# A change to a kernel

A Trainium2 kernel in Tile for eight cores. Each change is traced through the code before it is run; then its result is given, and at the end why.

## The inputs

From the reference program:

~~~python
D_MODEL = 1024
BATCH = 1
SEQ = 1024
DEPTH = 1
SSM_D_INNER = D_MODEL
SSM_HEAD_DIM = 64
SSM_HEADS = SSM_D_INNER // SSM_HEAD_DIM
SSM_GROUPS = 4
SSM_STATE = 128
SSM_CONV = 4
SSM_CHUNK = 128
SSM_CONV_DIM = SSM_D_INNER + 2 * SSM_GROUPS * SSM_STATE
ATT_D = D_MODEL
ATT_HEAD_DIM = 64
ATT_HEADS = ATT_D // ATT_HEAD_DIM
ATT_BLOCK = 128
RMS_EPS = 1e-6
IN_SPLITS = (SSM_D_INNER, SSM_CONV_DIM, SSM_HEADS, ATT_D, ATT_D, ATT_D, ATT_HEADS, ATT_D, D_MODEL, D_MODEL)
IN_COLS = SSM_D_INNER + SSM_CONV_DIM + SSM_HEADS + 4 * ATT_D + ATT_HEADS + 2 * D_MODEL
kernel_name = 'hybrid_ssd_fox_gated_merge'
_drawn_inputs = setup_float32
def setup_float32(seed: int = 0) -> dict:
    key = jax.random.key(0)
    ks = jax.random.split(key, 16)
    f32 = jnp.float32
    nl = DEPTH
    nrm = jax.random.normal
    x = nrm(ks[0], (BATCH, SEQ, D_MODEL), f32)
    pre_norm_g = 1.0 + 0.05 * nrm(ks[1], (nl, D_MODEL), f32)
    w_in = nrm(ks[2], (nl, D_MODEL, IN_COLS), f32) * D_MODEL ** -0.5
    conv_w = nrm(ks[3], (nl, SSM_CONV, SSM_CONV_DIM), f32) * SSM_CONV ** -0.5
    conv_b = 0.02 * nrm(ks[4], (nl, SSM_CONV_DIM), f32)
    dt0 = jnp.exp(jax.random.uniform(ks[5], (nl, SSM_HEADS), f32, minval=math.log(1e-3), maxval=math.log(1e-1)))
    dt_bias = dt0 + jnp.log(-jnp.expm1(-dt0))
    a_log = jnp.log(jax.random.uniform(ks[6], (nl, SSM_HEADS), f32, minval=1.0, maxval=16.0))
    d_skip = 1.0 + 0.1 * nrm(ks[7], (nl, SSM_HEADS), f32)
    ssm_norm_g = 1.0 + 0.05 * nrm(ks[8], (nl, SSM_D_INNER), f32)
    fgate_b = jax.random.uniform(ks[9], (nl, ATT_HEADS), f32, minval=1.0, maxval=4.0)
    w_branch_ssm = nrm(ks[10], (nl, SSM_D_INNER, D_MODEL), f32) * SSM_D_INNER ** -0.5
    w_branch_att = nrm(ks[11], (nl, ATT_D, D_MODEL), f32) * ATT_D ** -0.5
    w_out = nrm(ks[12], (nl, D_MODEL, D_MODEL), f32) * D_MODEL ** -0.5
    post_norm_g = 1.0 + 0.05 * nrm(ks[13], (nl, D_MODEL), f32)
    return {'x': x, 'pre_norm_g': pre_norm_g, 'w_in': w_in, 'conv_w': conv_w, 'conv_b': conv_b,
            'dt_bias': dt_bias, 'a_log': a_log, 'd_skip': d_skip, 'ssm_norm_g': ssm_norm_g,
            'fgate_b': fgate_b, 'w_branch_ssm': w_branch_ssm, 'w_branch_att': w_branch_att,
            'w_out': w_out, 'post_norm_g': post_norm_g}
def setup_float32(seed=0):
    import zlib
    import numpy as np
    out = dict(_drawn_inputs(seed))
    spreads = {}
    factors = {'conv_b': 2.977}
    for name, (base, spread) in spreads.items():
        noise = np.random.default_rng([zlib.crc32(name.encode()), seed]).standard_normal(out[name].shape)
        drawn = base * np.exp(spread * noise) if base else spread * noise
        out[name] = __import__('jax').numpy.asarray(drawn.astype(out[name].dtype))
    for name, factor in factors.items():
        out[name] = (out[name] * factor).astype(out[name].dtype)
    return out
def setup_inputs():
    return {k: jnp.asarray(v).astype(jnp.bfloat16) for k, v in setup_float32(0).items()}
~~~

## The kernel

This version passes the check below.

~~~python
from contextlib import ExitStack
import concourse.bass as bass
import concourse.tile as tile
from concourse import mybir
from concourse.libnrt import PhysicalAddress
from concourse.replica_groups import get_dma_mask_from_physical, logical_to_physical_core_id
F32 = mybir.dt.float32
BF = mybir.dt.bfloat16
ACT = mybir.ActivationFunctionType
ALU = mybir.AluOpType
AX = mybir.AxisListType
T = 1024
KT = 8
EPS = 1e-6
O_Z, O_XS, O_B, O_C, O_DT = 0, 1024, 2048, 2560, 3072
O_Q, O_K, O_V, O_F, O_ZA, O_GS, O_GA = 3088, 4112, 5136, 6160, 6176, 7200, 8224
def input_shard_spec():
    c8 = ("core_a", "core_b", "hbm")
    return {
        "dt_bias": (None, c8),
        "a_log": (None, c8),
        "d_skip": (None, c8),
        "fgate_b": (None, c8),
    }
class Ordered:
    def __init__(self, tc, engine):
        self._tc, self._engine = tc, engine
    def __getattr__(self, name):
        call = getattr(self._engine, name)
        def issue(*args, **kwargs):
            return self._tc.keep_in_program_order(call(*args, **kwargs))
        return issue
def kernel(tc: tile.TileContext, ins: dict, outs: list) -> None:
    nc = tc.nc
    pe, dve, act, pool, sp = (Ordered(tc, e) for e in (nc.tensor, nc.vector, nc.scalar, nc.gpsimd, nc.sync))
    win, out, x2 = ins["w_in"][0], outs[0], ins["x"][0]
    pid = nc.partition_id()
    grp = pid // 2
    bc = (pid % 2) * 512 + grp * 128
    groups = [list(range(8))]
    with (
        tc.sbuf_pool(name="sb", bufs=1) as sb,
        tc.psum_pool(name="ps", bufs=1) as ps,
        ExitStack() as exchanges,
    ):
        _n = [0]
        def S(shape, dt=BF, tag=None, bufs=1):
            _n[0] += 1
            return sb.tile(shape, dt, name=f"t{_n[0]}", tag=tag or f"t{_n[0]}", bufs=bufs)
        def P(tag, shape, dt):
            _n[0] += 1
            return ps.tile(list(shape), dt, name=f"p{_n[0]}", tag=tag, bufs=2)
        def P1(shape=(128, 512), dt=F32):
            return P("b1", shape, dt)
        def PM(shape=(128, 512), dt=F32):
            return P("mm", shape, dt)
        def P2(shape=(128, 1024), dt=F32):
            return P("b2", shape, dt)
        def load_cols(off, n, idx, width=None, tag=None):
            t = S([128, KT, width or n], tag=tag)
            sp.dma_start(out=t[:, :, 0:n], in_=win[:, bass.ds(idx * n + off, n)].rearrange("(k p) c -> p k c", p=128))
            return t
        xb = [S([128, 1024], BF, tag=f"pk{b}", bufs=2) for b in range(8)]
        rows_g = S([8, 128])
        rows = S([18, 128])
        act.dma_start(out=rows_g[:], in_=ins["pre_norm_g"][0].rearrange("(k p) -> k p", p=128))
        for b in range(8):
            sp.dma_start(out=xb[b][:], in_=x2[b * 128:(b + 1) * 128, :])
        wv = S([128, KT, 132])
        hp = S([128, 6])
        for i, off in enumerate((O_DT, O_F)):
            sp.dma_start(out=wv[:, :, 128 + 2 * i:130 + 2 * i], in_=win[:, bass.ds(pid * 2 + off, 2)].rearrange("(k p) c -> p k c", p=128))
        sp.dma_start(out=wv[:, :, 0:128], in_=win[:, bass.ds(pid * 128 + O_V, 128)].rearrange("(k p) c -> p k c", p=128))
        w_q = load_cols(O_Q, 128, pid, tag="w_q")
        for i, nm_ in enumerate(("dt_bias", "fgate_b", "a_log")):
            sp.dma_start(out=hp[:, 2 * i:2 * i + 2], in_=ins[nm_][0:1, :].to_broadcast([128, 2]))
        sp.dma_start(out=rows[0:8, :], in_=ins["ssm_norm_g"][0].rearrange("(k p) -> k p", p=128))
        for i, cols in enumerate((bass.ds(pid * 128, 128), bass.ds(bc + 1024, 128))):
            sp.dma_start(out=rows[8 + 4 * i:12 + 4 * i, :], in_=ins["conv_w"][0][:, cols])
            sp.dma_start(out=rows[16 + i:17 + i, :], in_=ins["conv_b"][0:1, cols])
        w_k = load_cols(O_K, 128, pid, tag="w_k")
        dsk16 = S([128, 1])
        for h in range(2):
            sp.dma_start(out=dsk16[h * 64:(h + 1) * 64, :], in_=ins["d_skip"][0:1, h:h + 1].to_broadcast([64, 1]))
        w_bc = S([128, KT, 128], tag="w_B")
        sp.dma_start(out=w_bc[:], in_=win[:, bass.ds(bc + O_B, 128)].rearrange("(k p) c -> p k c", p=128))
        w_xs = load_cols(O_XS, 128, pid, tag="w_xs")
        w_z = load_cols(O_Z, 128, pid, tag="w_z")
        w_za = load_cols(O_ZA, 128, pid, tag="w_za")
        w_g = S([128, KT, 2048], tag="w_g")
        for k in range(0, KT, 2):
            sp.dma_start(out=w_g[:, k:k + 2, :], in_=win[k * 128:(k + 2) * 128, O_GS:O_GS + 2048].rearrange("(k p) c -> p k c", p=128))
        w_bs = S([128, KT, 1024], tag="w_bs")
        w_ba = S([128, KT, 1024])
        for t, nm_ in ((w_bs, "w_branch_ssm"), (w_ba, "w_branch_att")):
            for k in range(0, KT, 4):
                sp.dma_start(out=t[:, k:k + 4, :], in_=ins[nm_][0][k * 128:(k + 4) * 128, :].rearrange("(k p) c -> p k c", p=128))
        x_own = [[S([128, 256]) for _ in range(2)] for _ in range(2)]
        pg_b = S([128, 256])
        for j in range(4):
            js = slice(j * 32, (j + 1) * 32)
            for c in range(2):
                for i in range(2):
                    sp.dma_start(out=x_own[c][i][js, :], in_=x2[bass.ds(pid * 64 + c * 512 + i * 32, 32), j * 256:(j + 1) * 256])
            sp.dma_start(out=pg_b[js, :], in_=ins["post_norm_g"][0:1, j * 256:(j + 1) * 256].to_broadcast([32, 256]))
        ident = S([128, 128])
        tri = S([128, 128])
        mask_qk = S([128, 128])
        mask_kq = S([128, 128])
        for t in (ident, tri, mask_qk, mask_kq):
            dve.memset(t[:], 0.0)
        pool.affine_select(out=ident[:], in_=ident[:], compare_op=ALU.not_equal, fill=1.0, base=0, pattern=[[-1, 128]], channel_multiplier=1)
        warm_w = S([128, 512])
        dve.memset(warm_w[:], 0.0)
        nhalf = S([128, 8], F32)
        dve.memset(nhalf[:], -0.5)
        warm = S([128, 1], F32)
        dve.memset(warm[:], 0.0)
        act.activation(warm[:], warm[:], ACT.Sqrt)
        eps = S([128, 2], F32)
        dve.memset(eps[:, 0:1], EPS)
        dve.memset(eps[:, 1:2], 4 * EPS)
        ones = S([128, 128])
        dve.memset(ones[:], 1.0)
        vx = S([128, 8, 2, 65])
        dve.memset(vx[:, :, :, 64], 1.0)
        lfc = [S([128, 2, 9, 2], F32) for _ in range(2)]
        for t in lfc:
            dve.memset(t[:, 1, 0, :], 0.0)
        csr = S([128, 128])
        dve.memset(csr[:], 0.0)
        nfs = S([128, 2, 8, 4])
        dve.memset(nfs[:, :, :, 3], 1.0)
        nm = [S([128, 8, 4]) for _ in range(2)]
        for h in range(2):
            dve.memset(nm[h][:, :, 0:3], 1.0)
        raws = [S([128, 3 + T], tag=f"raw{i}") for i in range(2)]
        for r_ in raws:
            dve.memset(r_[:, 0:3], 0.0)
        QA = [S([128, T]) for _ in range(2)]
        KA = [S([128, T]) for _ in range(2)]
        ys_r = S([128, 8, 128])
        ya_r = [S([128, 8, 64]) for _ in range(2)]
        BC = S([128, 2, T])
        cc = exchanges.enter_context(tc.collective(replica_groups=groups, shared_outs=[BC[:], ys_r[:], ya_r[0][:], ya_r[1][:]], sems=4))
        pw = PM()
        def warm_up(n):
            for _ in range(n):
                pe.matmul(pw[:], lhsT=warm_w[:, 0:128], rhs=warm_w[:], start=True, stop=True)
        warm_up(11)
        hT = S([128, KT, T], tag="hT")
        ssx = S([128, 8], F32)
        rsx = S([128, 8], F32)
        junk_a = S([128, 1024], tag="junk")
        junk_v = S([128, 1024], tag="yt")
        smalls = S([128, 32], F32)
        def sq_a(b):
            act.activation(junk_a[:], xb[b][:], ACT.Square, accum_out=ssx[:, b:b + 1])
        def sq_v(b):
            dve.scalar_tensor_tensor(out=junk_v[:], in0=xb[b][:], scalar=1.0, in1=xb[b][:], op0=ALU.mult, op1=ALU.mult, accum_out=ssx[:, b:b + 1])
        def rstd(b):
            sl = slice(b, b + 2)
            act.activation(rsx[:, sl], ssx[:, sl], ACT.Sqrt, scale=1.0 / 1024, bias=eps[:, 0:1])
            dve.reciprocal(rsx[:, sl], rsx[:, sl])
        def scale(b):
            dve.tensor_scalar(out=xb[b][:], in0=xb[b][:], scalar1=rsx[:, b:b + 1], scalar2=None, op0=ALU.mult)
        def transposes(half, k, on_act):
            pt = (P1, P2, PM)[k % 3]((128, 512), BF)
            for j in range(4):
                pe.transpose(pt[:, j * 128:(j + 1) * 128], xb[half * 4 + j][:, k * 128:(k + 1) * 128], ident[:])
            dst = hT[:, k, half * 512:(half + 1) * 512]
            if on_act:
                act.activation(dst, pt[:], ACT.Copy, scale=smalls[:, k:k + 1])
            else:
                dve.tensor_scalar(out=dst, in0=pt[:], scalar1=smalls[:, k:k + 1], scalar2=None, op0=ALU.mult)
        u = S([128, 8, 4], F32)
        def vproj(b):
            pv = (PM if b % 2 else P1)()
            for k in range(KT):
                pe.matmul(pv[:, 0:132], lhsT=hT[:, k, b * 128:(b + 1) * 128], rhs=wv[:, k, :], start=(k == 0), stop=(k == KT - 1))
            act.copy(vx[:, b, :, 0:64], pv[:, 0:128].rearrange("p (h d) -> p h d", h=2))
            act.copy(u[:, b, :], pv[:, 128:132])
        def proj_part(p, w, half, ks):
            for k in ks:
                pe.matmul(p[:], lhsT=w[:, k, :], rhs=hT[:, k, half * 512:(half + 1) * 512], start=(k == 0), stop=(k == KT - 1))
        def proj(w, half):
            p = PM()
            proj_part(p, w, half, range(KT))
            return p
        def qproj(half):
            sl = slice(half * 512, (half + 1) * 512)
            p = proj(w_q, half)
            act.activation(QA[0][0:64, sl], p[0:64, :], ACT.Copy, scale=0.125)
            dve.tensor_scalar(out=QA[1][0:64, sl], in0=p[64:128, :], scalar1=0.125, scalar2=None, op0=ALU.mult)
        def k_evac(p, half):
            sl = slice(half * 512, (half + 1) * 512)
            act.copy(KA[0][0:64, sl], p[0:64, :])
            act.copy(KA[1][0:64, sl], p[64:128, :])
        sq_a(0)
        sq_v(1)
        sq_a(2)
        sq_v(3)
        rstd(0)
        psm = P1()
        pe.matmul(psm[:, 0:8], lhsT=rows_g[:], rhs=ident[0:8, 0:8], start=True, stop=True)
        act.copy(smalls[:, 0:8], psm[:, 0:8])
        warm_up(3)
        scale(0)
        rstd(2)
        sq_a(4)
        sq_a(5)
        for b in range(1, 4):
            scale(b)
        for k in range(8):
            transposes(0, k, k in (0, 3, 6))
        sq_a(6)
        sq_v(7)
        rstd(4)
        rstd(6)
        scale(4)
        scale(5)
        for b in range(4):
            vproj(b)
        act.activation(warm[:], warm[:], ACT.Exp)
        scale(6)
        scale(7)
        pool.affine_select(out=tri[:], in_=tri[:], compare_op=ALU.is_gt, fill=1.0, base=0, pattern=[[-1, 128]], channel_multiplier=1)
        for h in range(2):
            pool.memset(QA[h][64:67, :], 1.0)
        pool.affine_select(out=mask_qk[:], in_=mask_qk[:], compare_op=ALU.is_ge, fill=-1e30, base=0, pattern=[[-1, 128]], channel_multiplier=1)
        pool.affine_select(out=mask_kq[:], in_=mask_kq[:], compare_op=ALU.is_ge, fill=-1e30, base=0, pattern=[[1, 128]], channel_multiplier=-1)
        qproj(0)
        for k in range(4):
            transposes(1, k, k in (0, 3))
        pk0 = PM()
        proj_part(pk0, w_k, 0, range(4))
        for k in range(4, 8):
            transposes(1, k, k in (4, 6))
        psm = PM()
        pe.matmul(psm[:, 0:18], lhsT=rows[:], rhs=ident[0:18, 0:18], start=True, stop=True)
        for b in range(4, 8):
            vproj(b)
        dve.tensor_copy(smalls[:, 8:26], psm[:, 0:18])
        dg = S([128, 8, 128])
        for i in (4, 5, 6, 7, 0, 1, 2, 3):
            pool.tensor_scalar(out=dg[:, i, :], in0=ident[:], scalar1=smalls[:, 16 + i:17 + i], scalar2=None, op0=ALU.mult)
        quarter = S([128, 32], F32)
        dve.tensor_reduce(out=quarter[:], in_=ident[:].rearrange("p (g t) -> p t g", t=32), op=ALU.add, axis=AX.X)
        sel = S([128, 16])
        dve.tensor_tensor(out=sel[:], in0=ident[:, 0:16], in1=ident[:, 32:48], op=ALU.add)
        dve.tensor_tensor(out=sel[:], in0=sel[:], in1=ident[:, 64:80], op=ALU.add)
        same_t = S([128, 128], F32)
        pool.tensor_copy(same_t[:].rearrange("p (g t) -> p g t", t=32), quarter[:].unsqueeze(1).to_broadcast([128, 4, 32]))
        dsk = S([128, 1], F32)
        pool.tensor_copy(dsk[:], dsk16[:])
        dve.tensor_tensor(out=u[:], in0=u[:], in1=hp[:, 0:4].unsqueeze(1).to_broadcast([128, 8, 4]), op=ALU.add)
        ua = S([128, 32], F32)
        uf = u[:].rearrange("p b c -> p (b c)")
        act.activation(ua[:], uf, ACT.Abs)
        act.activation(ua[:], ua[:], ACT.Exp, scale=-1.0)
        aexp = S([128, 2], F32)
        act.activation(aexp[:], hp[:, 4:6], ACT.Exp)
        act.activation(ua[:], ua[:], ACT.Ln, bias=1.0)
        proj_part(pk0, w_k, 0, range(4, 8))
        k_evac(pk0, 0)
        ua3 = ua[:].rearrange("p (b c) -> p b c", c=4)
        dt = S([128, 8, 2], F32)
        lf = lfc[0][:, 0, 0:8, :]
        da = S([128, 8, 2], F32)
        dve.scalar_tensor_tensor(out=dt[:], in0=u[:, :, 0:2], scalar=0.0, in1=ua3[:, :, 0:2], op0=ALU.max, op1=ALU.add)
        dve.scalar_tensor_tensor(out=lf, in0=u[:, :, 2:4], scalar=0.0, in1=ua3[:, :, 2:4], op0=ALU.min, op1=ALU.subtract)
        for h in range(2):
            dve.tensor_scalar(out=da[:, :, h], in0=dt[:, :, h], scalar1=aexp[:, h:h + 1], scalar2=-1.0, op0=ALU.mult, op1=ALU.mult)
        daf = da[:].rearrange("p b h -> p (b h)")
        dtf = dt[:].rearrange("p b h -> p (b h)")
        def split_steps(src, shape, parts):
            res = [S([128] + shape) for _ in range(parts)]
            rest = [src] + [S([128] + shape, F32)[:] for _ in range(parts - 1)]
            steps = []
            for i in range(parts):
                steps.append(lambda i=i: dve.tensor_copy(res[i][:], rest[i]))
                if i + 1 < parts:
                    steps.append(lambda i=i: dve.tensor_tensor(out=rest[i + 1], in0=rest[i], in1=res[i][:], op=ALU.subtract))
            return res, steps
        def prefix_steps():
            steps = [lambda: dve.tensor_copy(lfc[1][:, 1, 1:9, :], lfc[0][:, 0, 0:8, :])]
            cur = 1
            for d in (1, 2, 4):
                a, b = lfc[cur][:, 1], lfc[1 - cur][:, 1]
                steps.append(lambda a=a, b=b, d=d: (
                    dve.tensor_copy(b[:, 1:1 + d, :], a[:, 1:1 + d, :]),
                    dve.tensor_tensor(out=b[:, 1 + d:9, :], in0=a[:, 1 + d:9, :], in1=a[:, 1:9 - d, :], op=ALU.add)))
                cur = 1 - cur
            return steps
        def alternate(x, y):
            for i in range(max(len(x), len(y))):
                for z in (x, y):
                    if i < len(z):
                        z[i]()
        d2, d_steps = split_steps(daf, [16], 2)
        alternate(d_steps, prefix_steps())
        qproj(1)
        act.activation(warm[:], warm[:], ACT.Exp)
        pk1 = proj(w_k, 1)
        pcr = P1()
        for i in range(2):
            pe.matmul(pcr[0:16, 0:128], lhsT=d2[i][:], rhs=tri[:], start=(i == 0), stop=(i == 1))
        pcs = P1()
        for i in range(2):
            pe.matmul(pcs[:, 0:16], lhsT=tri[:], rhs=d2[i][:], start=(i == 0), stop=(i == 1))
        k_evac(pk1, 1)
        crest = S([128, 128], F32)
        l3, l_steps = split_steps(lfc[0][:, :, 0:8, :].rearrange("p a b h -> p a (b h)"), [2, 16], 3)
        alternate([
            lambda: dve.tensor_copy(csr[0:16, :], pcr[0:16, 0:128]),
            lambda: dve.tensor_tensor(out=crest[0:16, :], in0=pcr[0:16, 0:128], in1=csr[0:16, :], op=ALU.subtract),
            lambda: dve.tensor_copy(csr[32:48, :], crest[0:16, :]),
            lambda: dve.tensor_tensor(out=crest[0:16, :], in0=crest[0:16, :], in1=csr[32:48, :], op=ALU.subtract),
            lambda: dve.tensor_copy(csr[64:80, :], crest[0:16, :]),
        ], l_steps)
        cs = S([128, 16], F32)
        dve.tensor_copy(cs[:], pcs[:, 0:16])
        def forget_rows():
            pf = P1()
            for a, t in enumerate((tri, ones)):
                for i in range(3):
                    pe.matmul(pf[:, 0:16], lhsT=t[:], rhs=l3[i][:, a, :], start=(a == 0 and i == 0), stop=(a == 1 and i == 2))
            nf = [pf[:, 0:16].rearrange("p (b h) -> p h b", h=2)] + [S([128, 2, 8], F32)[:] for _ in range(2)]
            dve.tensor_scalar(out=nfs[:, :, :, 0], in0=nf[0], scalar1=-1.0, scalar2=None, op0=ALU.mult)
            dve.scalar_tensor_tensor(out=nf[1], in0=nf[0], scalar=-1.0, in1=nfs[:, :, :, 0], op0=ALU.mult, op1=ALU.subtract)
            dve.tensor_copy(nfs[:, :, :, 1], nf[1])
            dve.tensor_tensor(out=nf[2], in0=nf[1], in1=nfs[:, :, :, 1], op=ALU.subtract)
            dve.tensor_copy(nfs[:, :, :, 2], nf[2])
        seg = S([128, 2, T], F32, tag="seg")
        ecs = S([128, 2, T])
        te = S([128, 16], F32)
        dec = S([128, 16], F32)
        def decays(h, half):
            pb = P1()
            for c4 in range(4):
                c = half * 4 + c4
                pe.matmul(pb[:, c4 * 128:(c4 + 1) * 128], lhsT=sel[0:80, c * 2 + h:c * 2 + h + 1].to_broadcast([80, 128]), rhs=csr[0:80, :], start=True, stop=True)
            act.activation(ecs[:, h, half * 512:(half + 1) * 512], pb[:], ACT.Exp)
            for c4 in range(4):
                c = half * 4 + c4
                j = c * 2 + h
                dve.tensor_scalar(out=seg[:, h, c * 128:(c + 1) * 128], in0=pb[:, c4 * 128:(c4 + 1) * 128], scalar1=cs[:, j:j + 1], scalar2=0.0, op0=ALU.subtract, op1=ALU.min)
            ends = pb[:].rearrange("p (c l) -> p c l", l=128)[:, :, 127]
            cs_v = cs[:].rearrange("p (c h) -> p h c", h=2)[:, h, half * 4:(half + 1) * 4]
            dve.tensor_tensor(out=te[:].rearrange("p (c h) -> p h c", h=2)[:, h, half * 4:(half + 1) * 4], in0=ends, in1=cs_v, op=ALU.subtract)
            dve.tensor_copy(dec[:].rearrange("p (c h) -> p h c", h=2)[:, h, half * 4:(half + 1) * 4], ends)
        def to_rows(dst, cols):
            pr = P2((128, 512))
            for b in range(4):
                for g in range(2):
                    pe.matmul(pr[g * 64:g * 64 + 4, b * 128:(b + 1) * 128], lhsT=cols(g * 4 + b), rhs=ident[:], start=True, stop=True)
            for g in range(2):
                act.copy(dst[64:68, g * 512:(g + 1) * 512], pr[g * 64:g * 64 + 4, :])
        def frow(h):
            to_rows(KA[h], lambda b: nfs[:, h, b, :])
        def raw(i, w, half):
            p = proj(w, half)
            act.copy(raws[i][:, 3 + half * 512:3 + (half + 1) * 512], p[:])
        xsT, bcT = S([128, T]), S([128, T])
        BT, CT = BC[:, 0, :], BC[:, 1, :]
        pconv = {}
        def convs(i):
            for half in range(2):
                pc = pconv[i, half] = PM()
                for j in range(4):
                    pe.matmul(pc[:], lhsT=dg[:, i * 4 + j, :], rhs=raws[i][:, j + half * 512:j + half * 512 + 512], start=(j == 0), stop=(j == 3))
        def silus(i):
            for half in range(2):
                act.activation((xsT, bcT)[i][:, half * 512:(half + 1) * 512], pconv[i, half][:], ACT.Silu, bias=smalls[:, 24 + i:25 + i])
        szT = S([128, T])
        szaT = S([128, T])
        def gateproj(w, o, half):
            p = proj(w, half)
            act.activation(o[:, half * 512:(half + 1) * 512], p[:], ACT.Silu)
        def maxpass(h, qb):
            p = P2()
            w = (qb + 1) * 128
            for c0 in range(0, w, 512):
                c1 = min(w, c0 + 512)
                last = c1 == w
                pe.matmul(p[:, c0:c1], lhsT=QA[h][0:67, qb * 128:(qb + 1) * 128], rhs=KA[h][0:67, c0:c1], start=True, stop=not last)
                if last:
                    pe.matmul(p[:, qb * 128:w], lhsT=ident[:], rhs=mask_qk[:], start=False, stop=True)
            dve.tensor_reduce(out=nm[h][:, qb, 3:4], in_=p[:, 0:w], op=ALU.max, axis=AX.X, negate=True)
        def maxrow(h):
            to_rows(QA[h], lambda b: nm[h][:, b, :])
        steps = [(h, qb) for h in range(2) for qb in range(8)]
        def maxsteps(n):
            for _ in range(n):
                maxpass(*steps.pop(0))
        raw(1, w_bc, 0)
        forget_rows()
        decays(0, 0)
        raw(1, w_bc, 1)
        frow(0)
        decays(0, 1)
        raw(0, w_xs, 0)
        maxsteps(1)
        decays(1, 0)
        frow(1)
        convs(1)
        decays(1, 1)
        maxsteps(2)
        decay = S([128, 2, T], tag="dcy")
        act.activation(te[:], te[:], ACT.Exp)
        act.activation(dec[:], dec[:], ACT.Exp)
        for h in range(2):
            act.activation(decay[:, h, :], seg[:, h, :], ACT.Exp)
        w2 = S([128, 16], F32)
        dve.tensor_tensor(out=w2[:], in0=te[:], in1=dtf, op=ALU.mult)
        silus(1)
        for arm in tc.SwitchCoreId([mybir.EngineType.Pool]):
            rank, arrivals = arm.logical % 8, 0
            me = logical_to_physical_core_id(arm.logical, arm.node_id_4)
            for member in (arm.logical, arm.logical - rank + (rank ^ 1)):
                phys = logical_to_physical_core_id(member, arm.node_id_4)
                dst = PhysicalAddress.from_phys(phys, node_id=arm.node_id_4)
                cc.remote_dma(BC[:, rank % 2, :], bcT[:], remote_sem=cc.sems[3], pid=dst.pnc, routing_id=dst.rid, dma_engine_mask=get_dma_mask_from_physical(arm.pa.phys, phys))
                arrivals += bin(get_dma_mask_from_physical(phys, me)).count("1")
            cc.wait_inc(cc.sems[3], arrivals, acquire=[BC[:]])
        maxsteps(2)
        raw(0, w_xs, 1)
        maxsteps(2)
        convs(0)
        silus(0)
        maxsteps(1)
        gateproj(w_z, szT, 0)
        maxrow(0)
        hown = S([128, KT, 128], tag="raw0")
        for c in range(2):
            dve.tensor_copy(hown[:, :, c * 64:(c + 1) * 64], hT[:, :, bass.ds(pid * 64 + c * 512, 64)])
        ptx = P1((128, 1024), BF)
        for c in range(8):
            pe.transpose(ptx[:, c * 128:(c + 1) * 128], xsT[:, c * 128:(c + 1) * 128], ident[:])
        xdt = S([128, 16, 64], tag="w_xs")
        xde = S([128, 16, 64], tag="w_B")
        px3 = ptx[:].rearrange("p (c f) -> p c f", f=64)
        dve.tensor_tensor(out=xde[:], in0=px3, in1=w2[:].unsqueeze(2).to_broadcast([128, 16, 64]), op=ALU.mult)
        maxsteps(1)
        dve.tensor_tensor(out=xdt[:], in0=px3, in1=dtf.unsqueeze(2).to_broadcast([128, 16, 64]), op=ALU.mult)
        ptb = P1((128, 1024), BF)
        for c in range(8):
            pe.transpose(ptb[:, c * 128:(c + 1) * 128], BT[:, c * 128:(c + 1) * 128], ident[:])
        Bt = S([128, 1024], tag="w_C")
        act.copy(Bt[:], ptb[:])
        gateproj(w_z, szT, 1)
        maxsteps(1)
        G, CE = decay, ecs
        for h in range(2):
            pool.tensor_tensor(out=CE[:, h, :], in0=CT, in1=ecs[:, h, :], op=ALU.mult)
        cbm = S([128, T], tag="w_q")
        for half in range(2):
            pcb = P1()
            for c4 in range(4):
                c = half * 4 + c4
                pe.matmul(pcb[:, c4 * 128:(c4 + 1) * 128], lhsT=BT[:, c * 128:(c + 1) * 128], rhs=CT[:, c * 128:(c + 1) * 128], start=True, stop=True)
            dve.tensor_tensor(out=cbm[:, half * 512:(half + 1) * 512].rearrange("p (c l) -> p c l", l=128), in0=pcb[:].rearrange("p (c l) -> p c l", l=128), in1=tri[:].unsqueeze(1).to_broadcast([128, 4, 128]), op=ALU.mult)
        gateproj(w_za, szaT, 0)
        psts = [P1(), P1()]
        for c in range(8):
            pe.matmul(psts[c // 4][:, (c % 4) * 128:(c % 4 + 1) * 128], lhsT=Bt[:, c * 128:(c + 1) * 128], rhs=xde[:, 2 * c:2 * c + 2, :].rearrange("p a b -> p (a b)"), start=True, stop=True)
        prevf = S([128, 8, 128], F32, tag="seg")
        prevb = S([128, 8, 128], tag="w_k")
        dve.tensor_copy(prevf[:, 1, :], psts[0][:, 0:128])
        maxsteps(2)
        for c in range(2, 8):
            for h in range(2):
                hs = slice(h * 64, (h + 1) * 64)
                j = (c - 1) * 2 + h
                dve.scalar_tensor_tensor(out=prevf[:, c, hs], in0=prevf[:, c - 1, hs], scalar=dec[:, j:j + 1], in1=psts[(c - 1) // 4][:, (c - 1) % 4 * 128 + h * 64:(c - 1) % 4 * 128 + (h + 1) * 64], op0=ALU.mult, op1=ALU.add)
        gateproj(w_za, szaT, 1)
        act.activation(warm[:], warm[:], ACT.Exp)
        act.copy(prevb[:, 1:8, :], prevf[:, 1:8, :])
        maxsteps(2)
        for h in range(2):
            dve.tensor_tensor(out=G[:, h, :], in0=cbm[:], in1=decay[:, h, :], op=ALU.mult)
        tg = S([128, 16, 128], tag="tgate")
        def gate(q):
            p = PM()
            for j in range(4):
                m = q * 4 + j
                for k in range(KT):
                    pe.matmul(p[:, j * 128:(j + 1) * 128], lhsT=w_g[:, k, m * 128:(m + 1) * 128], rhs=hown[:, k, :], start=(k == 0), stop=(k == KT - 1))
            act.activation(tg[:, q * 4:(q + 1) * 4, :], p[:].rearrange("p (a b) -> p a b", b=128), ACT.Tanh, scale=0.5)
        oa = S([128, 8, 128])
        yaT = [S([128, 512], tag=f"ya{c}") for c in range(2)]
        Pk = {}
        pos = {}
        def scores(c, h, pr):
            p = P2()
            e0 = max(0, pr * 256 - c * 512)
            diag = pr * 256 >= c * 512
            for i in range(2):
                kb = 2 * pr + i
                f0 = e0 + 128 * i if diag else e0
                pe.matmul(p[:, i * 512 + f0:(i + 1) * 512], lhsT=KA[h][0:68, kb * 128:(kb + 1) * 128], rhs=QA[h][0:68, c * 512 + f0:(c + 1) * 512], start=True, stop=not diag)
                if diag:
                    pe.matmul(p[:, i * 512 + f0:i * 512 + f0 + 128], lhsT=ident[:], rhs=mask_kq[:], start=False, stop=True)
            tag = pr + 2 * h if c == 0 else (pr + 4 * (1 - h))
            e = S([128, 1024], BF, tag=f"pk{tag}", bufs=2)
            if diag:
                for i in range(2):
                    act.activation(e[:, i * 512 + e0 + 128 * i:(i + 1) * 512], p[:, i * 512 + e0 + 128 * i:(i + 1) * 512], ACT.Exp)
            else:
                act.activation(e[:], p[:], ACT.Exp)
            Pk[c, h, pr] = e
        def pv(c, h, qbs):
            if (c, h) not in pos:
                pos[c, h] = P1((128, 4, 65))
            po = pos[c, h]
            for qb in qbs:
                for kb in range(qb + 1):
                    o = (kb % 2) * 512 + (qb - 4 * c) * 128
                    pe.matmul(po[:, qb % 4, :], lhsT=Pk[c, h, kb // 2][:, o:o + 128], rhs=vx[:, kb, h, :], start=(kb == 0), stop=(kb == qb))
            if qbs[-1] % 4 < 3:
                return
            rec = S([128, 4], F32, tag="rec", bufs=2)
            dve.reciprocal(rec[:], po[:, :, 64])
            dve.tensor_tensor(out=oa[:, 4 * c:4 * c + 4, h * 64:(h + 1) * 64], in0=po[:, :, 0:64], in1=rec[:].unsqueeze(2).to_broadcast([128, 4, 64]), op=ALU.mult)
        def send_att(c):
            pt = P1((128, 512), BF)
            for j in range(4):
                pe.transpose(pt[:, j * 128:(j + 1) * 128], oa[:, 4 * c + j, :], ident[:])
            dve.tensor_tensor(out=yaT[c][:], in0=pt[:], in1=szaT[:, c * 512:(c + 1) * 512], op=ALU.mult)
            cc.remote_dma_broadcast_einops(ya_r[c][:], yaT[c][:], remote_sem=cc.sems[1 + c], rearrange="R p (S t) -> S p R t")
            cc.wait_inc(cc.sems[1 + c], 16, acquire=[ya_r[c][:]])
        yT = S([128, 8, 2, 64], tag="w_z")
        def ssd_out(half):
            py = P1()
            for h in range(2):
                hs = slice(h * 64, (h + 1) * 64)
                for c4 in range(4):
                    c = half * 4 + c4
                    o = py[hs, c4 * 128:(c4 + 1) * 128]
                    pe.matmul(o, lhsT=xdt[:, 2 * c + h, :], rhs=G[:, h, c * 128:(c + 1) * 128], start=True, stop=(c == 0))
                    if c > 0:
                        pe.matmul(o, lhsT=prevb[:, c, hs], rhs=CE[:, h, c * 128:(c + 1) * 128], start=False, stop=True)
            sl = slice(half * 512, (half + 1) * 512)
            yt = S([128, 512], tag="yt")
            dve.scalar_tensor_tensor(out=yt[:], in0=xsT[:, sl], scalar=dsk[:, 0:1], in1=py[:], op0=ALU.mult, op1=ALU.add)
            dve.tensor_tensor(out=yT[:, :, half, :], in0=yt[:].rearrange("p (s t) -> p s t", t=64), in1=szT[:, sl].rearrange("p (s t) -> p s t", t=64), op=ALU.mult)
        w_o = S([128, KT, 1024], tag="hT")
        for k in range(0, KT, 4):
            sp.dma_start(out=w_o[:, k:k + 4, :], in_=ins["w_out"][0][k * 128:(k + 4) * 128, :].rearrange("(k p) c -> p k c", p=128))
        gate(0)
        scores(0, 0, 0)
        maxsteps(1)
        gate(1)
        maxsteps(1)
        scores(0, 0, 1)
        ssd_out(0)
        ssd_out(1)
        cc.remote_dma_broadcast_einops(ys_r[:], yT[:].rearrange("p s c t -> p (s c t)"), remote_sem=cc.sems[0], rearrange="R p (S t) -> S p R t")
        cc.wait_inc(cc.sems[0], 16, acquire=[ys_r[:]])
        maxrow(1)
        scores(1, 0, 0)
        pv(0, 0, [0, 1, 2, 3])
        gate(2)
        scores(1, 0, 1)
        scores(0, 1, 0)
        sq = S([128, 8, 128], tag="w_B")
        dve.tensor_tensor(out=sq[:], in0=ys_r[:], in1=ys_r[:], op=ALU.mult)
        pss = PM()
        for g in range(4):
            for i in range(2):
                pe.matmul(pss[:, g:g + 1], lhsT=sq[:, 2 * g + i, :], rhs=ones[:, 0:1], start=(i == 0), stop=(i == 1))
        rg4 = S([128, 4], F32)
        dve.tensor_scalar(out=rg4[:], in0=pss[:, 0:4], scalar1=1.0 / 256, scalar2=EPS, op0=ALU.mult, op1=ALU.add)
        pool.tensor_tensor(out=rg4[:], in0=rg4[:], in1=nhalf[:, 0:4], op=ALU.pow)
        gate(3)
        rdg = S([128, 4, 128], tag="yt")
        for g in range(4):
            dve.tensor_scalar(out=rdg[:, g, :], in0=ident[:], scalar1=rg4[:, g:g + 1], scalar2=None, op0=ALU.mult)
        rg = PM()
        for g in range(4):
            pe.matmul(rg[:, g * 128:(g + 1) * 128], lhsT=ones[:], rhs=rdg[:, g, :], start=True, stop=True)
        yn = S([128, 8, 128], tag="w_C")
        for r in range(8):
            dve.scalar_tensor_tensor(out=yn[:, r, :], in0=ys_r[:, r, :], scalar=smalls[:, 8 + r:9 + r], in1=rg[:, (r // 2) * 128:(r // 2 + 1) * 128], op0=ALU.mult, op1=ALU.mult)
        scores(0, 1, 1)
        scores(1, 0, 2)
        pv(0, 1, [0, 1, 2, 3])
        scores(1, 0, 3)
        ms = S([128, 8, 128], tag="w_q")
        def ssm_branch(half):
            p = PM()
            for j in range(4):
                m = half * 4 + j
                for k in range(KT):
                    pe.matmul(p[:, j * 128:(j + 1) * 128], lhsT=w_bs[:, k, m * 128:(m + 1) * 128], rhs=yn[:, k, :], start=(k == 0), stop=(k == KT - 1))
            sl = slice(half * 4, (half + 1) * 4)
            dve.scalar_tensor_tensor(out=ms[:, sl, :], in0=tg[:, sl, :], scalar=1.0, in1=p[:].rearrange("p (a b) -> p a b", b=128), op0=ALU.add, op1=ALU.mult)
        ssm_branch(0)
        send_att(0)
        scores(1, 1, 0)
        pv(1, 0, [4, 5])
        scores(1, 1, 1)
        pv(1, 0, [6, 7])
        scores(1, 1, 2)
        scores(1, 1, 3)
        act.activation(warm[:], warm[:], ACT.Sqrt)
        ssm_branch(1)
        mT = [[S([128, 4, 64], tag=f"mT{c}{i}") for i in range(2)] for c in range(2)]
        def att_branch(c, half):
            p = PM((128, 4, 64))
            for j in range(4):
                m = half * 4 + j
                for k in range(KT):
                    pe.matmul(p[:, j, :], lhsT=w_ba[:, k, m * 128:(m + 1) * 128], rhs=ya_r[c][:, k, :], start=(k == 0), stop=(k == KT - 1))
            ts = slice(c * 64, (c + 1) * 64)
            t = mT[c][half]
            dve.scalar_tensor_tensor(out=t[:], in0=tg[:, 8 + half * 4:12 + half * 4, ts], scalar=1.0, in1=p[:], op0=ALU.add, op1=ALU.mult)
            dve.tensor_tensor(out=t[:], in0=t[:], in1=ms[:, half * 4:(half + 1) * 4, ts], op=ALU.add)
        pv(1, 1, [4, 5, 6, 7])
        att_branch(0, 0)
        send_att(1)
        exchanges.close()
        of = [[S([128, 256], tag=f"of{c}{i}") for i in range(2)] for c in range(2)]
        pos_o = {}
        def out_proj(c, i, half):
            if half == 0:
                pos_o[c, i] = P1((128, 256))
            po = pos_o[c, i]
            for k in range(half * 4, half * 4 + 4):
                for j in range(4):
                    pe.matmul(po[j * 32:(j + 1) * 32, :], lhsT=mT[c][half][:, k % 4, i * 32:(i + 1) * 32], rhs=w_o[:, k, j * 256:(j + 1) * 256], start=(k == 0), stop=(k == KT - 1))
        sss, rss = {}, {}
        def square(c, i):
            sss[c, i] = S([128, 1], F32)
            act.activation(junk_a[:, 0:256], pos_o[c, i][:], ACT.Square, accum_out=sss[c, i][:])
        def row_scale(c, i):
            rs = rss[c, i] = S([128, 1], F32)
            pq = P2((128, 4))
            pe.matmul(pq[:, 0:1], lhsT=same_t[:], rhs=sss[c, i][:], start=True, stop=True)
            act.activation(rs[:], pq[:, 0:1], ACT.Sqrt, scale=1.0 / 1024, bias=eps[:, 1:2])
            dve.reciprocal(rs[:], rs[:])
        def post_norm(c, i):
            t = S([128, 256], BF, tag="rc", bufs=2)
            dve.scalar_tensor_tensor(out=t[:], in0=pos_o[c, i][:], scalar=rss[c, i][:, 0:1], in1=pg_b[:], op0=ALU.mult, op1=ALU.mult)
            dve.tensor_tensor(out=of[c][i][:], in0=t[:], in1=x_own[c][i][:], op=ALU.add)
        o_r = S([128, 4, 8, 256], tag="w_g")
        scrap = S([1, 64])
        def send(cc, c, i):
            o2 = out[0][c * 512:(c + 1) * 512, :].rearrange("(r s t) f -> s t r f", s=2, t=32)[i]
            last = c == 1 and i == 1
            engines = [mybir.EngineType.Pool, mybir.EngineType.SP] + ([mybir.EngineType.Activation] if last else [])
            for arm in tc.SwitchCoreId(engines):
                rank = arm.logical % 8
                phys = logical_to_physical_core_id(arm.logical - rank, arm.node_id_4)
                dst = PhysicalAddress.from_phys(phys, node_id=arm.node_id_4)
                mask = get_dma_mask_from_physical(arm.pa.phys, phys)
                sem = cc.sems[2 * c + i]
                cc.remote_dma(o_r[:, 2 * c + i, rank, :], of[c][i][:], remote_sem=sem, pid=dst.pnc, routing_id=dst.rid, dma_engine_mask=mask)
                if rank == 0:
                    arrivals = sum(
                        bin(get_dma_mask_from_physical(logical_to_physical_core_id(arm.logical + r, arm.node_id_4), phys)).count("1")
                        for r in range(8)
                    )
                    cc.wait_inc(sem, arrivals, acquire=[o_r[:, 2 * c + i]])
                    for j in range(4):
                        q = nc.scalar if last and j % 2 else nc.sync
                        q.dma_start(out=o2[:, :, j * 256:(j + 1) * 256], in_=o_r[j * 32:(j + 1) * 32, 2 * c + i, :, :])
                elif rank == 7 and not last:
                    for j in range(4):
                        nc.sync.dma_start(out=scrap[0:1, j * 16:(j + 1) * 16], in_=x2[0:1, 0:16])
        with tc.collective(replica_groups=groups, shared_outs=[o_r[:]], sems=4) as cc:
            att_branch(0, 1)
            out_proj(0, 0, 0)
            out_proj(0, 0, 1)
            square(0, 0)
            out_proj(0, 1, 0)
            row_scale(0, 0)
            out_proj(0, 1, 1)
            square(0, 1)
            post_norm(0, 0)
            send(cc, 0, 0)
            att_branch(1, 0)
            row_scale(0, 1)
            post_norm(0, 1)
            send(cc, 0, 1)
            att_branch(1, 1)
            out_proj(1, 0, 0)
            out_proj(1, 0, 1)
            square(1, 0)
            out_proj(1, 1, 0)
            row_scale(1, 0)
            out_proj(1, 1, 1)
            square(1, 1)
            post_norm(1, 0)
            send(cc, 1, 0)
            row_scale(1, 1)
            post_norm(1, 1)
            send(cc, 1, 1)
~~~

## The check

Each version is built for the chip and then run in the instruction-level simulator with its race detector on. The run must end, and the outputs must be finite and agree with the reference within bounds. A version can fail by a data race, a semaphore race, a deadlock, NaN or inf, wrong values, a read of memory that it has not written, or a refusal by the build. The simulator fills memory that was never written with NaN and refuses most reads of bytes that still belong to an earlier tile. Tile gives a tile its slot at its first write; tiles of one tag take their slots in the order in which the code first writes them, while other ready work may be reordered; a deadlock over slots is found when the kernel is built.

## Change 1, to the kernel above

~~~diff
--- before.py
+++ after.py
@@ -366,7 +366,7 @@
         pconv = {}
         def convs(i):
             for half in range(2):
-                pc = pconv[i, half] = PM()
+                pc = pconv[i, half] = (PM if half else P1)()
                 for j in range(4):
                     pe.matmul(pc[:], lhsT=dg[:, i * 4 + j, :], rhs=raws[i][:, j + half * 512:j + half * 512 + 512], start=(j == 0), stop=(j == 3))
         def silus(i):
@@ -393,6 +393,7 @@
         def maxsteps(n):
             for _ in range(n):
                 maxpass(*steps.pop(0))
+        decay = S([128, 2, T], tag="dcy")
         raw(1, w_bc, 0)
         forget_rows()
         decays(0, 0)
@@ -402,17 +403,18 @@
         raw(0, w_xs, 0)
         maxsteps(1)
         decays(1, 0)
+        act.activation(decay[:, 0, :], seg[:, 0, :], ACT.Exp)
+        raw(0, w_xs, 1)
+        maxsteps(1)
         frow(1)
-        convs(1)
         decays(1, 1)
         maxsteps(2)
-        decay = S([128, 2, T], tag="dcy")
         act.activation(te[:], te[:], ACT.Exp)
         act.activation(dec[:], dec[:], ACT.Exp)
-        for h in range(2):
-            act.activation(decay[:, h, :], seg[:, h, :], ACT.Exp)
+        act.activation(decay[:, 1, :], seg[:, 1, :], ACT.Exp)
         w2 = S([128, 16], F32)
         dve.tensor_tensor(out=w2[:], in0=te[:], in1=dtf, op=ALU.mult)
+        convs(1)
         silus(1)
         for arm in tc.SwitchCoreId([mybir.EngineType.Pool]):
             rank, arrivals = arm.logical % 8, 0
@@ -424,9 +426,8 @@
                 arrivals += bin(get_dma_mask_from_physical(phys, me)).count("1")
             cc.wait_inc(cc.sems[3], arrivals, acquire=[BC[:]])
         maxsteps(2)
-        raw(0, w_xs, 1)
-        maxsteps(2)
         convs(0)
+        maxsteps(1)
         silus(0)
         maxsteps(1)
         gateproj(w_z, szT, 0)
~~~

### Trace

1. Hunks in order.
   - `convs`: the half 0 tile moves from tag `mm` to tag `b1`; half 1 stays on `mm`.
   - `decay` (tag `dcy`) is created before `raw(1, w_bc, 0)`.
   - `decay[:, 0, :]` is computed right after `decays(1, 0)`; `raw(0, w_xs, 1)` and a `maxsteps(1)` come next, ahead of `frow(1)`; `decay[:, 1, :]` is computed alone later; `convs(1)` goes after `w2`.
   - After the BC exchange, `raw(0, w_xs, 1)` and `maxsteps(2)` go, and `maxsteps(1)` is put between `convs(0)` and `silus(0)`.

2. PSUM space for the first hunk. `P` gives each tag two slots. `b1` takes 2 banks, `mm` 2, and `b2` with 1024 fp32 takes 2 x 2 = 4, so all 8 banks are used. `P1()` defaults to (128, 512) F32, 2 KiB, one bank, the same shape as `PM()`. No bank is added, and the four matmuls of one `pc` still fill one bank as one group, `start=(j == 0)` to `stop=(j == 3)`.

3. Can the new `b1` tiles wait on each other for ever? First writes on `b1` run: `pf`, pb(0,0), pb(0,1), pb(1,0), pb(1,1), pconv[1,0], pconv[0,0], `ptx`, `ptb`.
   - pconv[1,0] needs pb(1,0) gone; its readers are the `ecs` Exp, the `seg` subtractions, `te` and `dec`, all issued earlier on ACT and DVE.
   - pconv[0,0] needs pb(1,1) gone, likewise earlier.
   - `ptx` needs pconv[1,0] gone, read by `silus(1)`; `ptb` needs pconv[0,0] gone, read by `silus(0)`, which precedes it.
   Each slot is freed by instructions earlier in program order, so no cycle forms through `b1`.

4. The same for `mm`: raw(1,0), raw(1,1), raw(0,0), raw(0,1), pconv[1,1], pconv[0,1], then `gateproj(w_z, szT, 0)`. pconv[1,1] replaces raw(0,0), pconv[0,1] replaces raw(0,1), both already copied by ACT. The gate projection replaces pconv[1,1], read in `silus(1)`. At most two are live.

5. Is `seg[:, 0, :]` complete at the early Exp? `decays(0, 0)` writes columns 0 to 511 of head 0 and `decays(0, 1)` writes 512 to 1023; both precede `decays(1, 0)`. `decays(1, 1)` then writes only head 1. The head 1 Exp follows it. `te` and `dec` are exponentiated after all four calls, so no raw column is left. `prevf` takes tag `seg` only later, after both Exps have read it.

6. `decay` under its own tag has one tile, and `G` still aliases it. Both halves are written before `G[:, h, :]` is formed. Moving the `S` call claims nothing, since the slot comes at the first write.

7. Convolution inputs. `convs(1)` reads `raws[1]` columns 0 to 1026: 0 to 2 from the memset, 3 to 514 and 515 to 1026 from the two `raw(1, ...)` calls, both earlier. `convs(0)` needs `raw(0, w_xs, 1)`, which now comes even earlier. `w_xs` and `raws[0]` are reused by `xdt` and `hown`, both written after `convs(0)`; `xde` takes `w_B` after both `raw(1, ...)` calls.

8. The max-pass count. New order: 1, 1, 2, 2, 1, 1, then 1, 1, 2, 2, 1, 1, which is 16, so `steps` is emptied exactly. `maxrow(0)` comes after the first six calls: 8, exactly head 0 with qb 0 to 7. The second call, before `frow(1)`, is (0, 1), which reads `KA[0]` rows 64 to 66, written by `frow(0)` already. Head 1 starts after `maxrow(0)`, long after `frow(1)`.

9. `b2` order around the move: p(0,0), p(0,1), the `frow(1)` tile, p(0,2), p(0,3). Each is read by DVE or ACT straight after its matmuls, before the next pair needs the slot. The `maxsteps(1)` between `convs(0)` and `silus(0)` uses `b2` only, while the convolution tiles sit on `b1` and `mm`.

10. The exchange. `silus(1)` writes `bcT` before the Pool arms send it, and `cc.wait_inc(cc.sems[3], arrivals, acquire=[BC[:]])` keeps its count. Does a send depend on the partner's wait? `bcT` needs `convs(1)`, whose `dg` was built on Pool before the exchange, so no core needs the other's data to send. No semaphore changes.

11. Engine rules: ACT reads PSUM and writes SBUF in `silus`; a PSUM source on ScalarE is allowed by the Trainium skill's PSUM page. The same-bank accesses of PE, ACT and DVE are ordered by tile dependences.

12. Forecast: a pass. The riskiest new access is the `b1` tile held from `convs` to `silus`; `act.activation((xsT, bcT)[i]...` reads it before `ptx` or `ptb` needs the slot. The early `decay[:, 0, :]` is covered by `decays(0, 1)`.

Verdict before the run: it passes the check (chance of passing: 95 in 100).

### Result

The version passed the check.

## Why change 1 passed

A near version read memory that it had not written, or went out of bounds:

~~~text
concourse.bass_interp.WorkerFailure: Worker process crashed during simulation: 1 (exit code 1), 2 (exit code 1), 3 (exit code 1), 4 (exit code 1), 5 (exit code 1), 6 (exit code 1), 7 (exit code 1), 8 (exit code 1)
Worker 1 raised RuntimeError: Attempt to read data for sbuf tensor t42_223 (id: 47) accessed memory that's partially uninitialized
(The other workers' errors are in this exception's `raised`, and on stderr.)
~~~

From that version to this one:

~~~diff
--- before.py
+++ after.py
@@ -406,4 +406,5 @@
         act.activation(decay[:, 0, :], seg[:, 0, :], ACT.Exp)
         raw(0, w_xs, 1)
+        maxsteps(1)
         frow(1)
         decays(1, 1)
@@ -427,4 +428,5 @@
         maxsteps(2)
         convs(0)
+        maxsteps(1)
         silus(0)
         maxsteps(1)
~~~

The place most easily broken is the number of `maxpass` calls ahead of `maxrow(0)`. Each call pops one step and writes one entry, `nm[h][:, qb, 3:4]`; the early memset fills only `nm[h][:, :, 0:3]`. `maxrow(0)` multiplies `nm[0][:, b, :]` for b 0 to 7, so all eight steps of head 0 must come first.

In this version the calls are 1, 1, 2, 2, 1, 1, which makes 8: steps (0, 0) to (0, 7). The 8 calls after `maxrow(0)` serve head 1, before `maxrow(1)`.

The near version lacks both added `maxsteps(1)`, leaving 1 + 2 + 2 + 1 = 6. Column 3 for qb 6 and 7 is then unwritten when `maxrow(0)` reads it. Counting calls of `S` and `P` from the top makes `nm[0]` the 42nd, so it is named `t42`, which matches `t42_223`; the filled columns 0 to 2 explain "partially uninitialized". Only 14 steps would run in all, so `maxrow(1)` would also lack entries for qb 6 and 7; the run stopped earlier, so that is not run.

The deciding rule comes from the code (who writes column 3 before it is read); the message shows that the simulator refuses such a read.

The trace in hindsight. Step 8 decided it: "New order: 1, 1, 2, 2, 1, 1", recounted as 8 before `maxrow(0)` and 8 after, 16 in all, matching the length of `steps`. That is the very count the near version gets wrong, at 6 and 14. Steps 2 to 4 recount too: 2 + 2 + 4 banks, with `pconv[1,0]` following pb(1,0) in its slot. Step 12 named the `b1` tile as the riskiest access, while the near run failed on the count that step 8 closed. The result bears out steps 3 and 4 only in that the build found no deadlock over slots and the simulated run ended with right values; no run on a chip is shown.

To carry over. When calls that pop from a shared list are moved around a consumer, count the pops before it and check that every entry it reads has been written, in addition to checking that the total is unchanged.
